# A change to a kernel

A Trainium2 kernel in Tile for eight cores. Each change is traced through the code before it is run; then its result is given, and at the end why.

## The reference

~~~python
import math
import jax, jax.numpy as jnp
from jax import lax
import numpy as np
D_MODEL = 1024
BATCH = 1
SEQ = 1024
DEPTH = 1
D_MIX = D_MODEL
POOL_WINDOWS = (2, 4, 8, 16)
POOL_GROUPS = len(POOL_WINDOWS)
POOL_CH = 64
POOL_WIDTH = POOL_GROUPS * POOL_CH
MAX_WIN = max(POOL_WINDOWS)
HGRN_WIDTH = D_MIX - POOL_WIDTH
HGRN_HEAD_DIM = 128
HGRN_HEADS = HGRN_WIDTH // HGRN_HEAD_DIM
CHUNK = 64
D_FF = 4 * D_MODEL
RMS_EPS = 1e-5
IN_WIDTH = POOL_WIDTH + 4 * HGRN_WIDTH
kernel_name = "hymba_pool_hgrn2_hybrid"
def rms_norm(x, g, eps=RMS_EPS):
    xf = x.astype(jnp.float32)
    y = xf * lax.rsqrt(jnp.mean(xf * xf, axis=-1, keepdims=True) + eps)
    return (y * g.astype(jnp.float32)).astype(x.dtype)
def pool_mixer(u, w, scale):
    B, S, _ = u.shape
    uf = u.astype(jnp.float32)
    c = jnp.cumsum(uf, axis=1)
    cp = jnp.pad(c, ((0, 0), (MAX_WIN, 0), (0, 0)))
    t = jnp.arange(S)
    groups = []
    for gi, win in enumerate(POOL_WINDOWS):
        lo, hi = gi * POOL_CH, (gi + 1) * POOL_CH
        win_sum = c[:, :, lo:hi] - cp[:, MAX_WIN - win:MAX_WIN - win + S, lo:hi]
        cnt = jnp.minimum(t + 1, win).astype(jnp.float32)[None, :, None]
        groups.append(win_sum / cnt - uf[:, :, lo:hi])
    p = jnp.stack(groups, axis=2)
    y = jnp.einsum('bsgc,gcd->bsgd', p, w.astype(jnp.float32)).reshape(B, S, POOL_WIDTH)
    return (y * scale.astype(jnp.float32)).astype(u.dtype)
def _to_chunks(t, B, S):
    return t.reshape(B, S // CHUNK, CHUNK, HGRN_HEADS, HGRN_HEAD_DIM).transpose(1, 0, 3, 2, 4)
def hgrn2_mixer(q_raw, f_raw, i_raw, g_raw, lb, norm_g):
    B, S, _ = q_raw.shape
    z = f_raw.astype(jnp.float32)
    lbf = lb.astype(jnp.float32)
    log_f = jnp.logaddexp(jnp.log(lbf), jnp.log1p(-lbf) + jax.nn.log_sigmoid(z))
    k = (1.0 - lbf) * jax.nn.sigmoid(-z)
    q = jax.nn.silu(q_raw.astype(jnp.float32))
    v = i_raw.astype(jnp.float32)
    qc, kc, vc, fc = (_to_chunks(a, B, S) for a in (q, k, v, log_f))
    causal = jnp.tril(jnp.ones((CHUNK, CHUNK), dtype=bool))[None, None, :, :, None]
    def chunk_step(state, inp):
        qb, kb, vb, lfb = inp
        b = jnp.cumsum(lfb, axis=2)
        diff = jnp.where(causal, b[:, :, :, None, :] - b[:, :, None, :, :], -jnp.inf)
        scores = jnp.einsum('bhtk,bhsk,bhtsk->bhts', qb, kb, jnp.exp(diff))
        o = (jnp.einsum('bhts,bhsv->bhtv', scores, vb)
             + jnp.einsum('bhtk,bhkv->bhtv', qb * jnp.exp(b), state))
        b_last = b[:, :, -1:, :]
        new_state = (jnp.exp(b_last[:, :, 0, :])[..., None] * state
                     + jnp.einsum('bhsk,bhsv->bhkv', kb * jnp.exp(b_last - b), vb))
        return new_state, o
    s0 = jnp.zeros((B, HGRN_HEADS, HGRN_HEAD_DIM, HGRN_HEAD_DIM), jnp.float32)
    _, o = lax.scan(chunk_step, s0, (qc, kc, vc, fc))
    o = o.transpose(1, 0, 3, 2, 4).reshape(B, S, HGRN_HEADS, HGRN_HEAD_DIM)
    o = o * lax.rsqrt(jnp.mean(o * o, axis=-1, keepdims=True) + RMS_EPS)
    o = o.reshape(B, S, HGRN_WIDTH) * norm_g.astype(jnp.float32)
    o = o * jax.nn.silu(g_raw.astype(jnp.float32))
    return o.astype(q_raw.dtype)
def setup_float32(seed: int = 0) -> dict:
    key = jax.random.key(0)
    ks = jax.random.split(key, 12)
    f32 = jnp.float32
    x = jax.random.normal(ks[0], (BATCH, SEQ, D_MODEL), f32)
    norm_mix_g = 1.0 + 0.05 * jax.random.normal(ks[1], (DEPTH, D_MODEL), f32)
    w_in = jax.random.normal(ks[2], (DEPTH, D_MODEL, IN_WIDTH), f32) * D_MODEL ** -0.5
    pool_w = jax.random.normal(ks[3], (DEPTH, POOL_GROUPS, POOL_CH, POOL_CH), f32) * POOL_CH ** -0.5
    pool_scale = 1.0 + 0.1 * jax.random.normal(ks[4], (DEPTH, POOL_WIDTH), f32)
    hgrn_lb_logits = 0.5 * jax.random.normal(ks[5], (DEPTH, HGRN_WIDTH), f32)
    hgrn_norm_g = 1.0 + 0.05 * jax.random.normal(ks[6], (DEPTH, HGRN_WIDTH), f32)
    w_out = jax.random.normal(ks[7], (DEPTH, D_MIX, D_MODEL), f32) * D_MIX ** -0.5
    norm_mlp_g = 1.0 + 0.05 * jax.random.normal(ks[8], (DEPTH, D_MODEL), f32)
    w_up = jax.random.normal(ks[9], (DEPTH, D_MODEL, D_FF), f32) * D_MODEL ** -0.5
    w_down = jax.random.normal(ks[10], (DEPTH, D_FF, D_MODEL), f32) * D_FF ** -0.5
    final_norm_g = 1.0 + 0.05 * jax.random.normal(ks[11], (D_MODEL,), f32)
    return {"x": x, "norm_mix_g": norm_mix_g, "w_in": w_in, "pool_w": pool_w,
            "pool_scale": pool_scale, "hgrn_lb_logits": hgrn_lb_logits,
            "hgrn_norm_g": hgrn_norm_g, "w_out": w_out, "norm_mlp_g": norm_mlp_g,
            "w_up": w_up, "w_down": w_down, "final_norm_g": final_norm_g}
def reference_float32(x, norm_mix_g, w_in, pool_w, pool_scale, hgrn_lb_logits, hgrn_norm_g,
              w_out, norm_mlp_g, w_up, w_down, final_norm_g):
    lb_cum = jnp.cumsum(jax.nn.softmax(hgrn_lb_logits.astype(jnp.float32), axis=0), axis=0)
    lower_bounds = lb_cum - lb_cum[0:1]
    splits = [POOL_WIDTH + j * HGRN_WIDTH for j in range(4)]
    for l in range(DEPTH):
        h = rms_norm(x, norm_mix_g[l])
        u = h @ w_in[l]
        u_pool, q_raw, f_raw, i_raw, g_raw = jnp.split(u, splits, axis=-1)
        y_pool = pool_mixer(u_pool, pool_w[l], pool_scale[l])
        y_hgrn = hgrn2_mixer(q_raw, f_raw, i_raw, g_raw, lower_bounds[l], hgrn_norm_g[l])
        x = x + jnp.concatenate([y_pool, y_hgrn], axis=-1) @ w_out[l]
        h2 = rms_norm(x, norm_mlp_g[l])
        x = x + jnp.square(jax.nn.relu(h2 @ w_up[l])) @ w_down[l]
    return rms_norm(x, final_norm_g)
_drawn_inputs = setup_float32
def setup_float32(seed=0):
    import zlib
    import numpy as np
    out = dict(_drawn_inputs(seed))
    spreads = {}
    factors = {}
    for name, (base, spread) in spreads.items():
        noise = np.random.default_rng([zlib.crc32(name.encode()), seed]).standard_normal(out[name].shape)
        drawn = base * np.exp(spread * noise) if base else spread * noise
        out[name] = __import__('jax').numpy.asarray(drawn.astype(out[name].dtype))
    for name, factor in factors.items():
        out[name] = (out[name] * factor).astype(out[name].dtype)
    return out
def setup_inputs():
    return {k: jnp.asarray(v).astype(jnp.bfloat16) for k, v in setup_float32(0).items()}
def reference(**inputs):
    out = reference_float32(**{k: v.astype(jnp.float32) for k, v in inputs.items()})
    return jax.tree.map(lambda v: v.astype(jnp.bfloat16), out)
~~~

## The kernel

This version passes the check below. Parts that the changes do not touch are left out, as marked.

~~~python
import ml_dtypes
import numpy as np
import concourse.bass as bass
from concourse import mybir
from concourse.libnrt import (
    PhysicalAddress,
    get_dma_mask_from_physical,
    logical_to_physical_core_id,
)
BF = mybir.dt.bfloat16
F32 = mybir.dt.float32
ACT = mybir.ActivationFunctionType
OP = mybir.AluOpType
POOL_ENG = mybir.EngineType.Pool
EPS = 1e-5
def input_shard_spec():
    return {
        "x": (None, ("core_a", "core_b"), None),
        "pool_w": (None, "hbm", None, None),
        "pool_scale": (None, "hbm"),
        "hgrn_norm_g": (None, "hbm"),
        "w_up": (None, None, "hbm"),
        "w_down": (None, None, "hbm"),
    }
def _level_masks():
    s = np.arange(128)[:, None]
    j = np.arange(64)[None, :]
    cols = []
    for l in range(6):
        m = 1 << l
        cols.append((s // (2 * m) == j // m) & (s % (2 * m) < m))
    return np.concatenate(cols + [np.eye(128) > 0], axis=1).astype(ml_dtypes.bfloat16)
def _pool_bands():
    bf = ml_dtypes.bfloat16
    s, t = np.arange(128)[:, None], np.arange(128)[None, :]
    out = np.zeros((8, 128, 576), bf)
    for r in range(8):
        for g in range(2):
            win = ((2, 4), (8, 16))[r % 2][g]
            inside = (s <= t) & (s > t - win)
            cnt = np.minimum(t + 1, win) if r < 2 else np.full_like(t, win)
            first = (inside / cnt - (s == t)).astype(np.float32)
            high = first.astype(bf)
            out[r, :, g * 128 : g * 128 + 128] = high
            out[r, :, 256 + g * 128 : 384 + g * 128] = inside / win - (s == t)
            out[r, :, 512 + g * 16 : 528 + g * 16] = (first - high.astype(np.float32))[:, :16]
            out[r, :, 544 + g * 16 : 560 + g * 16] = ((s - 128 > t - win) / win)[:, :16]
    return out
def _gate(tc, dma, inst, why):
    tc.add_manual_dep(
        dma.ins, inst.ins.name,
        mybir.DependencyInfo(mybir.DependencyClass.Sync, mybir.DependencyReason.DATA), reason=why,
    )
def _peer(arm, rank):
    base = arm.logical - arm.logical % 8
    phys = logical_to_physical_core_id(base + rank, arm.node_id_4, trn_type="TRN2")
    return PhysicalAddress.from_phys(phys), get_dma_mask_from_physical(arm.pa.phys, phys)
def _bits(mask):
    return bin(mask).count("1")
def _low_bits(mask, n):
    picked = [e for e in range(16) if mask >> e & 1][:n]
    assert len(picked) == n
    return sum(1 << e for e in picked)
def kernel(tc, ins, outs):
    nc = tc.nc
# ... lines 66 to 69 left out
    with (
        tc.sbuf_pool(name="wts", bufs=1) as wp,
        tc.sbuf_pool(name="act", bufs=1) as ap,
        tc.sbuf_pool(name="rot", bufs=2) as rp,
        tc.psum_pool(name="psum", bufs=8) as pp,
        tc.manual_schedule(
            engines={mybir.EngineType.PE, mybir.EngineType.Activation, mybir.EngineType.DVE, POOL_ENG}
        ),
    ):
        def bank(shape, dt=F32, name="ps"):
            return pp.tile(shape, dt, name=name, tag="ps")
        warm_in = wp.tile([128, 128], BF, name="warm_in")
        nc.vector.memset(warm_in[:], 1.0)
        def keep_warm(n):
            ps = bank([128, 4, 128], name="warm")
            for _ in range(n):
                nc.tensor.matmul(
                    ps[:], warm_in[:], warm_in[:].unsqueeze(1).broadcast_to([128, 4, 128]), start=True, stop=True
                )
        keep_warm(8)
        xt = ap.tile([128, 2, 1024], BF, name="xt")
        xv = ins["x"][0].rearrange("(t p) d -> p t d", p=128)
        nc.sync.dma_start(out=xt[:, 0], in_=xv[:, 0])
        pid = nc.sync.partition_id()
        ident = wp.tile([128, 128], BF, name="ident_sb")
        nc.scalar.dma_start(out=xt[:, 1], in_=xv[:, 1])
        nc.scalar.preload_act_table_set("sigmoid_and_others")
        nc.scalar.dma_start(out=ident[:], in_=ident_d[:, :])
        gmix = wp.tile([8, 128], BF, name="gmix")
        nc.scalar.dma_start(out=gmix[:], in_=ins["norm_mix_g"].rearrange("o (k p) -> (o k) p", p=128))
        pid_act = nc.scalar.partition_id()
        c_sp = nc.sync.snap(pid & 1)
        o_sp = nc.sync.snap((pid + 1) & 1)
        w_in = wp.tile([128, 8, 1664], BF, name="w_in_sb")
        wv = ins["w_in"][0].rearrange("(k p) c -> p k c", p=128)
        def load_in(dst, base, width):
            nc.sync.dma_start(
                out=w_in[:, :, dst : dst + width], in_=wv[:, :, bass.ds(c_sp * width + base, width)]
            )
        F_, V_, Q_, G_, P_ = 0, 384, 768, 1152, 1536
        for k in (slice(0, 4), slice(4, 8)):
            nc.sync.dma_start(
                out=w_in[:, k, F_ : F_ + 384], in_=wv[:, k, bass.ds(c_sp * 384 + 1024, 384)]
            )
        load_in(Q_, 256, 384)
        load_in(V_, 1792, 384)
        load_in(P_, 0, 128)
        pscale = wp.tile([128, 1], BF, name="pscale")
        nc.sync.dma_start(out=pscale[:], in_=ins["pool_scale"].rearrange("o p -> p o"))
        ghn = wp.tile([128, 3], BF, name="ghn")
        nc.sync.dma_start(out=ghn[:], in_=ins["hgrn_norm_g"].rearrange("o (k p) -> p (o k)", p=128))
        gmlp = wp.tile([128, 4], BF, name="gmlp")
        nc.sync.dma_start(out=gmlp[:], in_=ins["norm_mlp_g"][0, bass.ds(c_sp * 512, 512)].rearrange("(k p) -> p k", p=128))
        load_in(G_, 2560, 384)
        bands = wp.tile([128, 576], BF, name="bands")
        nc.sync.dma_start(out=bands[:], in_=bands_d[bass.ds(pid, 1), :, :].rearrange("o p f -> p (o f)"))
        masks = wp.tile([128, 512], BF, name="masks")
        nc.sync.dma_start(out=masks[:], in_=masks_d[:, :])
        pw = wp.tile([128, 128], BF, name="pw")
        nc.vector.memset(pw[:], 0.0)
        for g in range(2):
            nc.sync.dma_start(out=pw[g * 64 : g * 64 + 64, g * 64 : g * 64 + 64], in_=ins["pool_w"][0, g])
        eps = wp.tile([128, 1], F32, name="eps")
        nc.vector.memset(eps[:], EPS)
        mhalf = wp.tile([128, 1], F32, name="mhalf")
        nc.vector.memset(mhalf[:], -0.5)
        ones = wp.tile([128, 128], BF, name="ones")
        nc.vector.memset(ones[:], 1.0)
        got = ap.tile([128, 3, 388], BF, name="got")
        halo = ap.tile([128, 128], BF, name="halo")
        nc.gpsimd.memset(got[:, :, 0:384], 0.0)
        nc.gpsimd.memset(got[:, :, 384:388], 1.0)
        nc.gpsimd.memset(halo[:], 0.0)
        yT = [ap.tile([128, 4, 128], BF, name=f"yT{t}") for t in range(2)]
        yTo = [ap.tile([128, 4, 128], BF, name=f"yTo{t}") for t in range(2)]
        h2To = [ap.tile([128, 4, 128], BF, name=f"h2To{t}") for t in range(2)]
        sro = ap.tile([128, 2], F32, name="sro")
        aTo = [[ap.tile([128, 8, 128], BF, name=f"aTo{t}{i}") for i in range(2)] for t in range(2)]
        sqo = [ap.tile([128, 1], F32, name=f"sqo{i}") for i in range(3)]
        fin = [ap.tile([128, 4, 2, 512], BF, name=f"fin{t}") for t in range(2)]
        yos = [ap.tile([128, 512], BF, name=f"yo{t}") for t in range(2)]
        shared = [got, halo, *yTo, *h2To, sro, *aTo[0], *aTo[1], *sqo, *fin]
        shared = [b[:] for b in shared]
        collective = tc.collective(replica_groups=[list(range(8))], shared_outs=shared, sems=15)
        cc = collective.__enter__()
        (s_state, s_halo, s_y0, s_y1, s_h0, s_h1, s_r, s_a0, s_a1, s_q0, s_q1, s_q2, s_f0, s_f1, s_f2) = cc.sems
        xo = wp.tile([128, 2, 512], BF, name="xo")
        nc.sync.dma_start(
            out=xo[:], in_=ins["x"][0, :, bass.ds(c_sp * 512, 512)].rearrange("(t p) d -> p t d", p=128)
        )
        w_out = [wp.tile([128, 4, 512], BF, name=f"w_out{i}") for i in range(2)]
        w_up = [wp.tile([128, 4, 2048], BF, name=f"w_up{i}") for i in range(2)]
        w_down = [wp.tile([128, 16, 512], BF, name="w_down0"), None]
        for i, r in enumerate((c_sp, o_sp)):
            own = bass.ds(c_sp * 512, 512)
            nc.sync.dma_start(out=w_out[i][:, 0], in_=ins["w_out"][0, bass.ds(r * 128, 128), own])
            nc.sync.dma_start(
                out=w_out[i][:, 1:4],
                in_=ins["w_out"][0, bass.ds(r * 384 + 256, 384), own].rearrange("(k p) n -> p k n", p=128),
            )
        gfin = wp.tile([128, 512], BF, name="gfin")
        def load_up(i, q, after, width=512):
            cols = slice(int(q * 512), int(q * 512) + width)
            dma = nc.sync.dma_start(
                out=w_up[i][:, :, cols],
                in_=ins["w_up"][0, bass.ds((c_sp, o_sp)[i] * 512, 512), cols].rearrange("(k p) c -> p k c", p=128),
            )
            if after is not None:
                _gate(tc, dma, after, "exchange first")
        def load_down(half, h, after):
            dma = nc.sync.dma_start(
                out=w_down[half][:, h * 8 : h * 8 + 8],
                in_=ins["w_down"][0, bass.ds((c_sp, o_sp)[half] * 2048 + h * 1024, 1024), :].rearrange(
                    "(k p) n -> p k n", p=128
                ),
            )
            _gate(tc, dma, after, "exchange first")
        def sum_sq(src, junk, on_act, ss):
            if on_act:
                nc.scalar.activation(junk, src, ACT.Square, scale=1.0 / 32, accum_out=ss)
            else:
                nc.vector.scalar_tensor_tensor(junk, src, 1.0 / 1024, src, OP.mult, OP.mult, accum_out=ss)
        def rstd_start(s2, add):
            rs = rp.tile([128, 1], F32, name="rs")
            add.tensor_scalar(rs[:], s2[:, 0:1], s2[:, 1:2], EPS, OP.add, OP.add)
            nc.gpsimd.tensor_tensor(rs[:], rs[:], mhalf[:], OP.pow)
            return rs
        def rstd_act(s2):
            rs = rp.tile([128, 1], F32, name="rs")
            nc.scalar.activation(rs[:], s2[:, 1:2], ACT.Ln, bias=s2[:, 2:3])
            nc.scalar.activation(rs[:], rs[:], ACT.Exp, scale=-0.5)
            return rs
        def transpose_in(hn, gain, dst, between=None):
            ps = [bank([128, 3, 128], BF) for _ in range(3)]
            for k in range(8):
                j = (0, 0, 0, 1, 1, 2, 2, 2)[k]
                nc.tensor.transpose(ps[j][:, k - (0, 3, 5)[j]], hn[:, k * 128 : k * 128 + 128], ident[:])
            for k in (slice(0, 3), slice(3, 5)):
                if k.start and between is not None:
                    between()
                n = k.stop - k.start
                nc.vector.tensor_tensor(
                    dst[:, k], ps[k.start // 3][:, :n], gain[:, k].unsqueeze(2).broadcast_to([128, n, 128]), OP.mult
                )
            for k in range(5, 8):
                nc.scalar.activation(dst[:, k], ps[2][:, k - 5], ACT.Copy, scale=gain[:, k : k + 1])
        mix = tc.sbuf_pool(name="mix", bufs=1)
        mp = mix.__enter__()
        gmix32 = wp.tile([128, 8], F32, name="gmix32")
        gmlp32 = wp.tile([128, 4], F32, name="gmlp32")
        pscale32 = wp.tile([128, 1], F32, name="pscale32")
        hT = mp.tile([128, 8, 256], BF, name="hT")
        hns, rss = [], []
        for t in range(2):
            hn = rp.tile([128, 1024], BF, name="hn")
            s2 = rp.tile([128, 2], F32, name="s2")
            sum_sq(xt[:, t, 0:512], hn[:, 0:512], True, s2[:, 0:1])
            sum_sq(xt[:, t, 512:1024], hn[:, 512:1024], False, s2[:, 1:2])
            hns.append(hn)
            rss.append(rstd_start(s2, nc.gpsimd if t else nc.vector))
        ps = bank([128, 8], BF, name="gT")
        nc.tensor.transpose(ps[:], gmix[:], ident[0:8, 0:8])
        nc.scalar.copy(gmix32[:], ps[:])
        keep_warm(1)
        ghn32 = wp.tile([128, 3], F32, name="ghn32")
        nc.vector.tensor_scalar(hns[0][:, 0:512], xt[:, 0, 0:512], rss[0][:], None, OP.mult)
        nc.scalar.activation(hns[0][:, 512:1024], xt[:, 0, 512:1024], ACT.Copy, scale=rss[0][:])
        transpose_in(
            hns[0], gmix32, hT[:, :, 0:128],
            lambda: nc.vector.tensor_scalar(hns[1][:], xt[:, 1], rss[1][:], None, OP.mult),
        )
        def proj_T(off):
            ps = bank([128, 256])
            for k in range(8):
                nc.tensor.matmul(
                    ps[:], w_in[:, k, off : off + 128], hT[:, k], start=(k == 0), stop=(k == 7)
                )
            return ps
        T0 = mp.tile([128, 3, 256], F32, name="T0")
        T0b = mp.tile([128, 3, 256], BF, name="T0b")
        K0 = mp.tile([128, 3, 256], BF, name="K0")
        qr = mp.tile([128, 3, 256], BF, name="qr")
        Q0 = mp.tile([128, 3, 256], BF, name="Q0")
        V = mp.tile([128, 2, 384], BF, name="V")
        G1 = mp.tile([128, 3, 256], BF, name="G1")
        def proj_tok(ps, t, off, width):
            for k in range(8):
                nc.tensor.matmul(
                    ps, hT[:, k, t * 128 : t * 128 + 128], w_in[:, k, off : off + width],
                    start=(k == 0), stop=(k == 7),
                )
        def blocks(x, m, heads=slice(0, 3)):
            return x[:, heads].rearrange("p h t -> p (h t)").rearrange("p (b two m) -> p b two m", two=2, m=m)
        A6 = mp.tile([128, 6, 64], BF, name="A6")
        nc.gpsimd.memset(A6[64:128], 0.0)
        Ts = [mp.tile([128, 3, 256 >> l], F32, name=f"T{l}") if l else T0 for l in range(8)]
        Ks = [mp.tile([128, 3, 256], BF, name=f"K{l}") if l else K0 for l in range(8)]
        Qs = [mp.tile([128, 3, 256], BF, name=f"Q{l}") if l else Q0 for l in range(8)]
        T7 = Ts[7]
        def pair_up(l, eng, heads=slice(0, 3)):
            Tl = blocks(Ts[l], 1, heads)
            eng.tensor_tensor(
                Ts[l + 1][:, heads].rearrange("p h t -> p (h t)"), Tl[:, :, 0, 0], Tl[:, :, 1, 0], OP.mult
            )
        def climb(X, l, side, copy, heads=slice(0, 3)):
            m = 1 << l
            src, dst, Tl = blocks(X[l], m, heads), blocks(X[l + 1], m, heads), blocks(Ts[l], 1, heads)
            nb = src.shape[1]
            copy(dst[:, :, 1 - side], src[:, :, 1 - side])
            nc.vector.tensor_tensor(
                dst[:, :, side], src[:, :, side], Tl[:, :, 1 - side].broadcast_to([128, nb, m]), OP.mult
            )
        act_copy, pool_copy = nc.scalar.copy, nc.gpsimd.tensor_copy
        psF = [bank([128, 256]) for h in range(3)]
        def forget(t, h, k):
            nc.tensor.matmul(
                psF[h][:, t * 128 : t * 128 + 128], w_in[:, k, F_ + h * 128 : F_ + h * 128 + 128],
                hT[:, k, t * 128 : t * 128 + 128], start=(k == 0), stop=(k == 4),
            )
# ... lines 289 to 296 left out
        for h in range(3):
            one = slice(h, h + 1)
            nc.scalar.activation(T0[:, h], psF[h][:], ACT.Sigmoid)
            nc.scalar.activation(K0[:, h], psF[h][:], ACT.Sigmoid, scale=-1.0)
            climb(Ks, 0, 0, pool_copy, one)
            pair_up(0, nc.vector, one)
            pair_up(1, nc.gpsimd, one)
            climb(Ks, 1, 0, pool_copy, one)
        for h in range(3):
            nc.scalar.activation(T0b[:, h], psF[h][:], ACT.Sigmoid)
        nc.scalar.preload_act_table_set("silu_and_others")
        pair_up(2, nc.gpsimd)
        climb(Ks, 2, 0, pool_copy)
        for l in range(3, 7):
            pair_up(l, nc.gpsimd)
        psQ = [proj_T(Q_ + h * 128) for h in range(3)]
        for h in range(3):
            nc.scalar.activation(qr[:, h], psQ[h][:], ACT.Silu)
        climb(Ks, 3, 0, act_copy)
        nc.vector.tensor_tensor(Q0[:], qr[:], T0b[:], OP.mult)
        psV = [bank([128, 384]) for t in range(2)]
        for t in range(2):
            proj_tok(psV[t][:], t, V_, 384)
        pay = ap.tile([128, 516], BF, name="pay")
        u_tok = [mp.tile([128, 128], BF, name="u_tok0")[:], pay[:, 388:516]]
# ... lines 322 to 332 left out
        dT = mp.tile([128, 3, 128], BF, name="dT")
        nc.gpsimd.tensor_tensor(
            dT[:], ident[:].unsqueeze(1).broadcast_to([128, 3, 128]),
            T7[:, :, 1:2].broadcast_to([128, 3, 128]), OP.mult,
        )
        nc.gpsimd.tensor_tensor(pay[:, 384:387], T7[:, :, 0], T7[:, :, 1], OP.mult)
        nc.gpsimd.memset(pay[:, 387:388], 0.0)
        climb(Qs, 3, 1, pool_copy)
        for t in range(2):
            nc.scalar.copy(u_tok[t], psP[:, t])
        KT = mp.tile([128, 6, 128], BF, name="KT")
# ... lines 344 to 348 left out
        U = [None, None]
        U0 = mp.tile([128, 3, 128], BF, name="U0")
        A = [[mp.tile([128, 512], BF, name=f"A{h}{c}") for c in range(2)] for h in range(3)]
        sc = [[None, None] for _ in range(3)]
        def chunk_state(c, h, stop):
            nc.tensor.matmul(
                U[c][:, h], KT[:, c * 3 + h], V[:, c, h * 128 : h * 128 + 128], start=True, stop=stop
            )
        def gate_proj(h):
            ps = proj_T(G_ + h * 128)
            nc.scalar.activation(G1[:, h], ps[:], ACT.Silu)
            if h == 1:
                for g in range(2):
                    nc.scalar.activation(G1[:, g], G1[:, g], ACT.Copy, scale=ghn32[:, g : g + 1])
# ... lines 363 to 375 left out
        def masked(h, c):
            nc.vector.tensor_tensor(A[h][c][:], sc[h][c][:], masks[:], OP.mult)
        psG0 = bank([128, 256])
        def gate0(ks):
            for k in ks:
                nc.tensor.matmul(psG0[:], w_in[:, k, G_ : G_ + 128], hT[:, k], start=(k == 0), stop=(k == 7))
# ... lines 382 to 388 left out
        for arm in tc.SwitchCoreId([POOL_ENG], n=512):
# ... lines 390 to 406 left out
        for arm in tc.SwitchCoreId([POOL_ENG], n=512):
# ... lines 408 to 423 left out
        def load_up_half(i, q, after):
            load_up(i, q, after, 256)
        def after_send(loads):
            sent = nc.gpsimd.memset(rp.tile([1, 1], F32, name="sent")[:], 0.0)
            for load, *args in loads:
                load(*args, sent)
        after_send([(load_up, 0, 0), (load_up, 0, 1), (load_up, 0, 2), (load_up_half, 0, 3)])
        Q8 = mp.tile([128, 3, 128], BF, name="Q8")
# ... lines 432 to 443 left out
        raw = mp.tile([128, 512], BF, name="raw")
# ... lines 445 to 449 left out
        for arm in tc.SwitchCoreId([POOL_ENG], n=512):
            before = arm.logical % 8 // 2
            if before:
                cc.wait_inc(s_state, 4 * before, acquire=[got[:]])
                cc.wait_inc(s_halo, 4, acquire=[halo[:]])
        wj = mp.tile([128, 2, 3], F32, name="wj")
        nc.gpsimd.tensor_copy(wj[:], got[:, 1:3, 384:387])
# ... lines 457 to 474 left out
        pT = mp.tile([128, 256], BF, name="pT")
        part = mp.tile([128, 3, 128], F32, name="state_part")
        S0 = mp.tile([128, 3, 128], BF, name="S0")
# ... lines 478 to 504 left out
        def chunk_state_out(c):
            ps = po[c]
            for h in range(3):
# ... lines 508 to 511 left out
                nc.tensor.matmul(
                    ps[:, h], S0[:, h], Q8[:, h] if c else Qs[7][:, h, 0:128],
                    start=False, stop=True, skip_group_check=True,
                )
            sq = mp.tile([128, 3, 128], BF, name=f"sq{c}")
            nc.scalar.activation(sq[:], ps[:], ACT.Square)
            sqs.append(sq)
        def chunk_norm(c):
            pn = bank([128, 3, 128])
            nc.tensor.matmul(pn[:], ones[:], sqs[c][:], start=True, stop=True)
            rs = mp.tile([128, 3, 128], F32, name=f"rso{c}")
            nc.scalar.activation(rs[:], pn[:], ACT.Ln, scale=1.0 / 128, bias=eps[:])
            rso.append(rs)
        def chunk_rstd(c):
            nc.scalar.activation(rso[c][:], rso[c][:], ACT.Exp, scale=-0.5)
        def chunk_gate(c):
            tok = slice(c * 128, c * 128 + 128)
            og = mp.tile([128, 3, 128], F32, name=f"og{c}")
            nc.vector.tensor_tensor(og[:], po[c][:], G1[:, :, tok], OP.mult)
            ogs.append(og)
        def chunk_y(c):
            nc.vector.tensor_tensor(yT[c][:, 1:4], ogs[c][:], rso[c][:], OP.mult)
        def pair_send(src, dst, sem):
            for arm in tc.SwitchCoreId([POOL_ENG], n=512):
                pa, mask = _peer(arm, (arm.logical % 8) ^ 1)
                assert mask == 0xFFFF
                cc.remote_dma(dst, src, remote_sem=sem, pid=pa.pnc, routing_id=pa.rid, dma_engine_mask=mask)
        po.append(bank([128, 3, 128]))
        chunk_out(0, range(3))
        po.append(bank([128, 3, 128]))
        chunk_state_out(0)
        chunk_out(1, (0,))
        for g in range(2):
            rows, ch = slice(g * 64, g * 64 + 64), slice(g * 64, g * 64 + 64)
            nc.tensor.matmul(
                psB[rows, 0:16], halo[96:128, ch], bands[96:128, 544 + g * 16 : 560 + g * 16],
                start=False, stop=True, skip_group_check=True,
            )
# ... lines 550 to 556 left out
        def pool_y(t):
            nc.vector.tensor_scalar(
                yT[t][:, 0], psY[:, t * 128 : t * 128 + 128], pscale32[:], None, OP.mult
            )
        pool_y(0)
        chunk_out(1, (2,))
        chunk_state_out(1)
        chunk_y(0)
        pair_send(yT[0][:], yTo[0][:], s_y0)
        pool_y(1)
        chunk_gate(1)
        halves = (slice(0, 256), slice(256, 512))
        opss = [[bank([128, 256]) for n in range(2)] for t in range(2)]
        def add_x(t):
            for n in range(2):
                nc.tensor.matmul(
                    opss[t][n][:], ident[:], xo[:, t, halves[n]], start=True, stop=False, skip_group_check=True
                )
        def out_proj(t, i):
            src = (yT, yTo)[i][t]
            for n in range(2):
                for k in range(4):
                    nc.tensor.matmul(
                        opss[t][n][:], src[:, k], w_out[i][:, k, halves[n]],
                        start=False, stop=(i == 1 and k == 3), skip_group_check=True,
                    )
        add_x(0)
# ... lines 584 to 587 left out
        chunk_y(1)
        pair_send(yT[1][:], yTo[1][:], s_y1)
        mix.__exit__(None, None, None)
        late = tc.sbuf_pool(name="late", bufs=1, reuse_waits="tile")
        lp = late.__enter__()
        w_down[1] = lp.tile([128, 16, 512], BF, name="w_down1")
        x1b = [lp.tile([128, 512], BF, name=f"x1b{t}") for t in range(2)]
        h2T = [lp.tile([128, 4, 128], BF, name=f"h2T{t}") for t in range(2)]
        aT = [[lp.tile([128, 8, 128], BF, name=f"aT{t}{i}") for i in range(2)] for t in range(2)]
        x1 = [lp.tile([128, 512], F32, name=f"x1_{t}") for t in range(2)]
        x2 = [lp.tile([128, 512], F32, name=f"x2_{t}") for t in range(2)]
        x2g = [lp.tile([128, 512], F32, name=f"x2g{t}") for t in range(2)]
        junk = lp.tile([128, 512], BF, name="junk")
        ssx = lp.tile([128, 2, 2], F32, name="ssx")
        def residual(t):
            nc.vector.tensor_copy(x1b[t][:, halves[0]], opss[t][0][:])
            nc.scalar.copy(x1b[t][:, halves[1]], opss[t][1][:])
        def residual_T(t):
            ps = [bank([128, 2, 128], BF) for n in range(2)]
            for k in range(4):
                nc.tensor.transpose(ps[k // 2][:, k % 2], x1b[t][:, k * 128 : k * 128 + 128], ident[:])
            nc.vector.tensor_tensor(
                h2T[t][:, 0:2], ps[0][:], gmlp32[:, 0:2].unsqueeze(2).broadcast_to([128, 2, 128]), OP.mult
            )
            for k in (2, 3):
                nc.scalar.activation(h2T[t][:, k], ps[1][:, k - 2], ACT.Copy, scale=gmlp32[:, k : k + 1])
            pair_send(h2T[t][:], h2To[t][:], (s_h0, s_h1)[t])
        def keep_x1(t):
            for n in range(2):
                nc.scalar.activation(
                    junk[:, halves[n]], opss[t][n][:], ACT.Square, scale=1.0 / 32, accum_out=ssx[:, t, n : n + 1]
                )
                nc.vector.tensor_copy(x1[t][:, halves[n]], opss[t][n][:])
        def up(ps, t, g, i):
            for q in range(4):
                f = g * 4 + q
                for k in range(4):
                    nc.tensor.matmul(
                        ps[:, q], w_up[i][:, k, f * 128 : f * 128 + 128], (h2T, h2To)[i][t][:, k],
                        start=(i == 0 and q == 0 and k == 0), stop=(i == 1 and q == 3 and k == 3),
                        skip_group_check=True,
                    )
        def up_bank():
            return bank([128, 4, 128], name="up")
        def relu_sq(t, g, ps):
            r = rp.tile([128, 4, 128], F32, name="r", bufs=2)
            nc.scalar.activation(r[:], ps[:], ACT.Relu)
            g2 = g % 2 * 4
            nc.vector.tensor_tensor(aT[t][g // 2][:, g2 : g2 + 4], r[:], r[:], OP.mult)
            if g % 2:
                pair_send(aT[t][g // 2][:], aTo[t][g // 2][:], (s_a0, s_a1)[t])
        def up_all(t, g):
            ps = up_bank()
            for i in range(2):
                up(ps, t, g, i)
            relu_sq(t, g, ps)
        after_send([(load_up_half, 0, 3.5), (load_up, 1, 0)])
        cc.wait_inc(s_y0, 16, acquire=[yTo[0][:]])
        cc.wait_inc(s_y1, 16, acquire=[yTo[1][:]])
        out_proj(0, 1)
        residual(0)
# ... lines 649 to 659 left out
        sr = lp.tile([128, 2], F32, name="sr")
        nc.vector.tensor_tensor(sr[:], ssx[:, :, 0], ssx[:, :, 1], OP.add)
        for g in (1, 2, 3):
            pss.append(up_bank())
            up(pss[g], 0, g, 0)
        cc.wait_inc(s_h0, 16, acquire=[h2To[0][:]])
        pair_send(sr[:], sro[:], s_r)
        cc.wait_inc(s_h1, 16, acquire=[h2To[1][:]])
        for g in range(4):
            up(pss[g], 0, g, 1)
            relu_sq(0, g, pss[g])
            if g == 1:
                after_send([(load_down, 0, 1)])
        after_send([(load_down, 1, 0), (load_down, 1, 1)])
        nc.sync.dma_start(
            out=gfin[:], in_=ins["final_norm_g"][bass.ds(c_sp * 512, 512)].unsqueeze(0).broadcast_to([128, 512])
        )
        for g in range(3):
            up_all(1, g)
        cc.wait_inc(s_r, 16, acquire=[sro[:]])
        ms = lp.tile([128, 2], F32, name="ms")
        r2 = lp.tile([128, 2], F32, name="r2")
        r2s = lp.tile([128, 1], F32, name="r2s")
        nc.vector.scalar_tensor_tensor(ms[:], sr[:], EPS, sro[:], OP.add, OP.add)
        nc.vector.reciprocal(r2[:], ms[:])
        nc.vector.tensor_scalar(r2s[:], r2[:, 1:2], 1.0 / 32, None, OP.mult)
        cc.wait_inc(s_a0, 32, acquire=[b[:] for b in aTo[0]])
        most, rest = slice(0, 256), slice(256, 512)
        x1r = [lp.tile([128, 256], BF, name=f"x1r{i}") for i in range(2)]
        nc.vector.tensor_scalar(x1r[0][:], x1[1][:, rest], ms[:, 1:2], None, OP.mult)
        nc.vector.scalar_tensor_tensor(x1r[1][:], x1[1][:, rest], ms[:, 1:2], x1r[0][:], OP.mult, OP.subtract)
        def down(ps, t, cols, i, first=None):
            if first is not None:
                for n in range(2):
                    nc.tensor.matmul(ps[:], ident[:], first[n][:], start=(n == 0), stop=False, skip_group_check=True)
            for q in range(2):
                for k in range(8):
                    nc.tensor.matmul(
                        ps[:], (aT, aTo)[i][t][q][:, k], w_down[i][:, q * 8 + k, cols],
                        start=(first is None and i == 0 and q == 0 and k == 0),
                        stop=(i == 1 and q == 1 and k == 7), skip_group_check=True,
                    )
        def add_x1(t, ps, cols):
            nc.vector.scalar_tensor_tensor(
                x2[t][:, cols], ps[:], r2[:, t : t + 1], x1[t][:, cols], OP.mult, OP.add
            )
        def times_gain(t, cols):
            nc.vector.tensor_tensor(x2g[t][:, cols], x2[t][:, cols], gfin[:, cols], OP.mult)
        def to_rank0(t, near, far):
            for arm in tc.SwitchCoreId([POOL_ENG], n=512):
                me = arm.logical % 8
                if me:
                    pa, mask = _peer(arm, 0)
                    cc.remote_dma(
                        fin[t][:, me // 2, me % 2], yos[t][:], remote_sem=near if me < 4 else far,
                        pid=pa.pnc, routing_id=pa.rid, dma_engine_mask=mask,
                    )
        def final_rstd(last, bias):
            rs = rp.tile([128, 1], F32, name="rs")
            nc.scalar.activation(rs[:], last, ACT.Ln, bias=bias)
            nc.scalar.activation(rs[:], rs[:], ACT.Exp, scale=-0.5)
            return rs
        full = slice(0, 512)
        ss = [rp.tile([128, 1], F32, name=f"ss{i}", bufs=1) for i in range(3)]
        sb = [rp.tile([128, 1], F32, name=f"sb{i}", bufs=1) for i in range(3)]
        ps = bank([128, 512])
        for i in range(2):
            down(ps, 0, full, i)
        add_x1(0, ps, full)
        sum_sq(x2[0][:], junk[:], True, ss[0][:])
        pair_send(ss[0][:], sqo[0][:], s_q0)
        nc.vector.tensor_scalar(sb[0][:], ss[0][:], EPS, None, OP.add)
        times_gain(0, full)
        up_all(1, 3)
        cc.wait_inc(s_q0, 16, acquire=[sqo[0][:]])
        rs0 = final_rstd(sqo[0][:], sb[0][:])
        nc.vector.tensor_scalar(yos[0][:], x2g[0][:], rs0[:], None, OP.mult)
        to_rank0(0, s_f0, s_f0)
        cc.wait_inc(s_a1, 32, acquire=[b[:] for b in aTo[1]])
        ps = bank([128, 256])
        psr = bank([128, 256])
        down(ps, 1, most, 0)
        down(psr, 1, rest, 0, x1r)
        down(ps, 1, most, 1)
        add_x1(1, ps, most)
        sum_sq(x2[1][:, most], junk[:, most], True, ss[1][:])
        pair_send(ss[1][:], sqo[1][:], s_q1)
        times_gain(1, most)
        cc.wait_inc(s_q1, 16, acquire=[sqo[1][:]])
        nc.vector.tensor_scalar(sb[1][:], ss[1][:], sqo[1][:], EPS, OP.add, OP.add)
        down(psr, 1, rest, 1)
        nc.scalar.activation(junk[:, rest], psr[:], ACT.Square, scale=r2s[:], accum_out=ss[2][:])
        pair_send(ss[2][:], sqo[2][:], s_q2)
        sums_sent = nc.gpsimd.memset(rp.tile([1, 1], F32, name="sent")[:], 0.0)
        nc.vector.tensor_scalar(sb[2][:], ss[2][:], sb[1][:], None, OP.add)
        nc.vector.scalar_tensor_tensor(x2g[1][:, rest], psr[:], r2[:, 1:2], gfin[:, rest], OP.mult, OP.mult)
        cc.wait_inc(s_q2, 16, acquire=[sqo[2][:]])
        rs1 = final_rstd(sqo[2][:], sb[2][:])
        nc.vector.tensor_scalar(yos[1][:, 0:320], x2g[1][:, 0:320], rs1[:], None, OP.mult)
        nc.scalar.activation(yos[1][:, 320:512], x2g[1][:, 320:512], ACT.Copy, scale=rs1[:])
        to_rank0(1, s_f1, s_f2)
        for arm in tc.SwitchCoreId([POOL_ENG], n=512):
            if arm.logical % 8 == 0:
                cc.wait_inc(s_f0, 80, acquire=[fin[0][:]])
                cc.wait_inc(s_f1, 48, acquire=[fin[1][:, 0:2]])
                cc.wait_inc(s_f2, 32, acquire=[fin[1][:, 2:4]])
        collective.__exit__(None, None, None)
        late.__exit__(None, None, None)
        ov = out[0].rearrange("(g t p) d -> p g t d", g=4, t=2)
        def write(dst, src):
            return nc.sync.dma_start(out=dst, in_=src, cond=(pid == 0))
        nc.scalar.dma_start(
            out=ov[:, 2:4, 1], in_=fin[1][:, 2:4].rearrange("p g a b -> p g (a b)"), cond=(pid_act == 0)
        )
        for t in range(2):
            write(ov[:, 0, t, 0:512], yos[t][:])
            write(ov[:, 0, t, 512:1024], fin[t][:, 0, 1])
            for gs in (slice(1, 2), slice(2, 4))[: 2 - t]:
                dma = write(ov[:, gs, t], fin[t][:, gs].rearrange("p g a b -> p g (a b)"))
                if t == 0 and gs.start == 2:
                    _gate(tc, dma, sums_sent, "the last sums first")
~~~

## The check

Each version is built for the chip and then run in the instruction-level simulator with its race detector on. The run must end, and the outputs must be finite and agree with the reference within bounds. A version can fail by a data race, a semaphore race, a deadlock, NaN or inf, wrong values, a read of memory that it has not written, or a refusal by the build. The simulator fills memory that was never written with NaN and refuses most reads of bytes that still belong to an earlier tile. Tile gives a tile its slot at its first write; tiles of one tag take their slots in the order in which the code first writes them, while other ready work may be reordered; a deadlock over slots is found when the kernel is built. The race detector takes semaphore waits and drains, with what follows from them, as order. Queue order serves between TensorE's matmuls and transposes, except in the row-tile case below; on another engine it does not order a compute instruction's write after an earlier compute instruction's read, whatever the distance. It also counts as data races, when nothing orders them, two engines on one PSUM bank and 32-partition quadrant, reads included; two matmuls from different row tiles of one tiling mode into one bank and quadrant; and two Pool instructions in which different Q7 cores both read or both write the same 16 partitions, the cores being counted from each operand's start partition. A wait on an engine's compute instruction covers its earlier compute instructions. Most reads of SBUF or PSUM bytes last written under another tensor's name are refused, padding included.

## Change 1, to the kernel above

~~~diff
--- before.py
+++ after.py
@@ -146,13 +146,19 @@
         sro = ap.tile([128, 2], F32, name="sro")
         aTo = [[ap.tile([128, 8, 128], BF, name=f"aTo{t}{i}") for i in range(2)] for t in range(2)]
         sqo = [ap.tile([128, 1], F32, name=f"sqo{i}") for i in range(3)]
-        fin = [ap.tile([128, 4, 2, 512], BF, name=f"fin{t}") for t in range(2)]
-        yos = [ap.tile([128, 512], BF, name=f"yo{t}") for t in range(2)]
-        shared = [got, halo, *yTo, *h2To, sro, *aTo[0], *aTo[1], *sqo, *fin]
+        fin0 = ap.tile([128, 4, 2, 512], BF, name="fin0")
+        fin1 = ap.tile([128, 4, 2, 256], BF, name="fin1")
+        fin2 = ap.tile([128, 4, 2, 258], BF, name="fin2")
+        nc.gpsimd.memset(fin1[:], 0.0)
+        nc.gpsimd.memset(fin2[:, :, :, 256:258], 0.0)
+        yos0 = ap.tile([128, 512], BF, name="yos0")
+        early = ap.tile([128, 256], BF, name="early")
+        final = ap.tile([128, 258], BF, name="final")
+        shared = [got, halo, *yTo, *h2To, sro, *aTo[0], *aTo[1], *sqo, fin0, fin1, fin2]
         shared = [b[:] for b in shared]
-        collective = tc.collective(replica_groups=[list(range(8))], shared_outs=shared, sems=15)
+        collective = tc.collective(replica_groups=[list(range(8))], shared_outs=shared, sems=16)
         cc = collective.__enter__()
-        (s_state, s_halo, s_y0, s_y1, s_h0, s_h1, s_r, s_a0, s_a1, s_q0, s_q1, s_q2, s_f0, s_f1, s_f2) = cc.sems
+        (s_state, s_halo, s_y0, s_y1, s_h0, s_h1, s_r, s_a0, s_a1, s_q0, s_q1, s_q2, s_e, s_f0, s_f1, s_f2) = cc.sems
         xo = wp.tile([128, 2, 512], BF, name="xo")
         nc.sync.dma_start(
             out=xo[:], in_=ins["x"][0, :, bass.ds(c_sp * 512, 512)].rearrange("(t p) d -> p t d", p=128)
@@ -705,20 +711,44 @@
             )
         def times_gain(t, cols):
             nc.vector.tensor_tensor(x2g[t][:, cols], x2[t][:, cols], gfin[:, cols], OP.mult)
-        def to_rank0(t, near, far):
+        def to_rank0(dst, src, near, far):
             for arm in tc.SwitchCoreId([POOL_ENG], n=512):
                 me = arm.logical % 8
                 if me:
                     pa, mask = _peer(arm, 0)
                     cc.remote_dma(
-                        fin[t][:, me // 2, me % 2], yos[t][:], remote_sem=near if me < 4 else far,
+                        dst[:, me // 2, me % 2], src[:], remote_sem=near if me < 4 else far,
                         pid=pa.pnc, routing_id=pa.rid, dma_engine_mask=mask,
                     )
-        def final_rstd(last, bias):
-            rs = rp.tile([128, 1], F32, name="rs")
-            nc.scalar.activation(rs[:], last, ACT.Ln, bias=bias)
-            nc.scalar.activation(rs[:], rs[:], ACT.Exp, scale=-0.5)
-            return rs
+        def early_to_rank0():
+            for arm in tc.SwitchCoreId([POOL_ENG], n=512):
+                me = arm.logical % 8
+                pa, mask = _peer(arm, me ^ 1)
+                pa0, mask0 = _peer(arm, 0)
+                far = me >= 4
+                mine = _low_bits(mask & ~mask0 if far else mask, 4)
+                sends = [
+                    bass.RemoteDMATransfer(
+                        dma_engine_mask=mine, srcs=[ss[1][:]],
+                        dsts=[bass.Dst(sqo[1][:], rid=pa.rid, pnc=pa.pnc, write_sem=s_q1.sem)],
+                        alu_op=bass.HOSTGEN_ALU_COPY,
+                    )
+                ]
+                if me:
+                    sends.append(
+                        bass.RemoteDMATransfer(
+                            dma_engine_mask=_low_bits(mask0 & ~mine, 8 if far else 12), srcs=[early[:]],
+                            dsts=[
+                                bass.Dst(fin1[:, me // 2, me % 2], rid=pa0.rid, pnc=pa0.pnc, write_sem=s_e.sem)
+                            ],
+                            alu_op=bass.HOSTGEN_ALU_COPY,
+                        )
+                    )
+                cc.remote_dma_fused(sends)
+        def final_rstd(last, bias, rs):
+            ln = rp.tile([128, 1], F32, name="rs")
+            nc.scalar.activation(ln[:], last, ACT.Ln, bias=bias)
+            nc.scalar.activation(rs, ln[:], ACT.Exp, scale=-0.5)
         full = slice(0, 512)
         ss = [rp.tile([128, 1], F32, name=f"ss{i}", bufs=1) for i in range(3)]
         sb = [rp.tile([128, 1], F32, name=f"sb{i}", bufs=1) for i in range(3)]
@@ -732,9 +762,10 @@
         times_gain(0, full)
         up_all(1, 3)
         cc.wait_inc(s_q0, 16, acquire=[sqo[0][:]])
-        rs0 = final_rstd(sqo[0][:], sb[0][:])
-        nc.vector.tensor_scalar(yos[0][:], x2g[0][:], rs0[:], None, OP.mult)
-        to_rank0(0, s_f0, s_f0)
+        rs0 = rp.tile([128, 1], F32, name="rs0", bufs=1)
+        final_rstd(sqo[0][:], sb[0][:], rs0[:])
+        nc.vector.tensor_scalar(yos0[:], x2g[0][:], rs0[:], None, OP.mult)
+        to_rank0(fin0, yos0, s_f0, s_f0)
         cc.wait_inc(s_a1, 32, acquire=[b[:] for b in aTo[1]])
         ps = bank([128, 256])
         psr = bank([128, 256])
@@ -743,9 +774,9 @@
         down(ps, 1, most, 1)
         add_x1(1, ps, most)
         sum_sq(x2[1][:, most], junk[:, most], True, ss[1][:])
-        pair_send(ss[1][:], sqo[1][:], s_q1)
-        times_gain(1, most)
-        cc.wait_inc(s_q1, 16, acquire=[sqo[1][:]])
+        nc.vector.tensor_tensor(early[:], x2[1][:, most], gfin[:, most], OP.mult)
+        early_to_rank0()
+        cc.wait_inc(s_q1, 4, acquire=[sqo[1][:]])
         nc.vector.tensor_scalar(sb[1][:], ss[1][:], sqo[1][:], EPS, OP.add, OP.add)
         down(psr, 1, rest, 1)
         nc.scalar.activation(junk[:, rest], psr[:], ACT.Square, scale=r2s[:], accum_out=ss[2][:])
@@ -754,27 +785,43 @@
         nc.vector.tensor_scalar(sb[2][:], ss[2][:], sb[1][:], None, OP.add)
         nc.vector.scalar_tensor_tensor(x2g[1][:, rest], psr[:], r2[:, 1:2], gfin[:, rest], OP.mult, OP.mult)
         cc.wait_inc(s_q2, 16, acquire=[sqo[2][:]])
-        rs1 = final_rstd(sqo[2][:], sb[2][:])
-        nc.vector.tensor_scalar(yos[1][:, 0:320], x2g[1][:, 0:320], rs1[:], None, OP.mult)
-        nc.scalar.activation(yos[1][:, 320:512], x2g[1][:, 320:512], ACT.Copy, scale=rs1[:])
-        to_rank0(1, s_f1, s_f2)
+        rs1 = final[:, 256:258].bitcast(F32)
+        final_rstd(sqo[2][:], sb[2][:], rs1)
+        nc.vector.tensor_scalar(final[:, 0:256], x2g[1][:, rest], rs1, None, OP.mult)
+        to_rank0(fin2, final, s_f1, s_f2)
+        nc.vector.tensor_scalar(fin2[:, 0, 0, 0:256], x2g[1][:, rest], rs1, None, OP.mult)
+        nc.scalar.activation(fin1[:, 0, 0], early[:], ACT.Copy, scale=rs1)
         for arm in tc.SwitchCoreId([POOL_ENG], n=512):
             if arm.logical % 8 == 0:
-                cc.wait_inc(s_f0, 80, acquire=[fin[0][:]])
-                cc.wait_inc(s_f1, 48, acquire=[fin[1][:, 0:2]])
-                cc.wait_inc(s_f2, 32, acquire=[fin[1][:, 2:4]])
+                cc.wait_inc(s_f0, 80, acquire=[fin0[:]])
+                cc.wait_inc(s_e, 68, acquire=[fin1[:]])
+                cc.wait_inc(s_f1, 48, acquire=[fin2[:, 0:2]])
+                cc.wait_inc(s_f2, 32, acquire=[fin2[:, 2:4]])
         collective.__exit__(None, None, None)
         late.__exit__(None, None, None)
         ov = out[0].rearrange("(g t p) d -> p g t d", g=4, t=2)
         def write(dst, src):
             return nc.sync.dma_start(out=dst, in_=src, cond=(pid == 0))
-        nc.scalar.dma_start(
-            out=ov[:, 2:4, 1], in_=fin[1][:, 2:4].rearrange("p g a b -> p g (a b)"), cond=(pid_act == 0)
-        )
-        for t in range(2):
-            write(ov[:, 0, t, 0:512], yos[t][:])
-            write(ov[:, 0, t, 512:1024], fin[t][:, 0, 1])
-            for gs in (slice(1, 2), slice(2, 4))[: 2 - t]:
-                dma = write(ov[:, gs, t], fin[t][:, gs].rearrange("p g a b -> p g (a b)"))
-                if t == 0 and gs.start == 2:
-                    _gate(tc, dma, sums_sent, "the last sums first")
+        def write_tile1(dma_start, cols, src, cond):
+            gs, c = cols
+            for a in range(2):
+                dma_start(
+                    out=ov[:, gs, 1, a * 512 + c.start : a * 512 + c.stop], in_=src[:, gs, a, 0:256], cond=cond
+                )
+        write(ov[:, 0, 0, 0:512], yos0[:])
+        write(ov[:, 0, 0, 512:1024], fin0[:, 0, 1])
+        for gs in (slice(1, 2), slice(2, 4)):
+            dma = write(ov[:, gs, 0], fin0[:, gs].rearrange("p g a b -> p g (a b)"))
+            if gs.start == 2:
+                _gate(tc, dma, sums_sent, "the last sums first")
+        near, far = slice(0, 2), slice(2, 4)
+        write_tile1(nc.sync.dma_start, (near, rest), fin2, pid == 0)
+        write_tile1(nc.scalar.dma_start, (far, rest), fin2, pid_act == 0)
+        for g, c in ((0, 1), (1, 0), (1, 1), (2, 0), (2, 1), (3, 0), (3, 1)):
+            rs = fin2[:, g, c, 256:258].bitcast(F32)
+            if g == 3:
+                nc.scalar.activation(fin1[:, g, c], fin1[:, g, c], ACT.Copy, scale=rs)
+            else:
+                nc.vector.tensor_scalar(fin1[:, g, c], fin1[:, g, c], rs, None, OP.mult)
+        write_tile1(nc.sync.dma_start, (near, most), fin1, pid == 0)
+        write_tile1(nc.scalar.dma_start, (far, most), fin1, pid_act == 0)
~~~

### Trace

1. Hunks, in the diff's order.
 - Buffers: `fin`/`yos` become `fin0` [128,4,2,512], `fin1` [128,4,2,256], `fin2` [128,4,2,258], `yos0`, `early` [128,256] and `final` [128,258], all bf16. Pool memsets `fin1` and the last two columns of each `fin2` slot. `shared` lists the three `fin`s.
 - Semaphores: 15 become 16; `s_e` is new.
 - `to_rank0` takes a destination and a source. `early_to_rank0` is new. `final_rstd` writes into a given AP and keeps the logarithm under the name `rs`.
 - Tile 0: `rs0` is its own one-slot tile; `yos0` goes to `fin0`.
 - Tile 1, first 256 columns: `early` is sent unscaled, fused with the `ss[1]` exchange; the `s_q1` wait drops from 16 to 4; `times_gain(1, most)` goes.
 - Tile 1, last 256 columns: `final` carries them plus the fp32 rstd in columns 256:258. Rank 0 waits for `s_e` at 68.
 - Output: `fin2` is written out, `fin1` is scaled in place, then written out.

2. Engine masks and counts. Do 4 and 68 match the increments? The old code asserts `mask == 0xFFFF` for a pair, and its `s_f0` count of 80 is 3·16 + 4·8, so near ranks reach rank 0 over 16 engines and far ranks over 8.
 - Rank 1: `mine` is the low 4 of 16; `mask0 & ~mine` has 12 bits, and 12 are taken.
 - Rank 4: `mask & ~mask0` has 8 bits, of which 4 are taken; `mask0 & ~mine` keeps all 8, and 8 are taken.
 - Rank 7 repeats rank 4. Rank 0 sends only `ss[1]`.
 No `assert len(picked) == n` trips, and the two masks of one fused call are disjoint. `s_e` gets 3·12 + 4·8 = 68, exactly the wait. Each `s_q1` gets 4 from its only sender. The Trainium skill's DMA page says that participating engines each post a +1 after their data; a wait for the full sum therefore covers every sender.

3. Can 12 engines carry 128 partitions? 128 is not divisible by 12. The skill's rule on choosing k concerns ordinary DGE copies; for this fused transfer with an explicit mask it does not say how rows are shared. The constant 68 requires every masked engine to post. This remains a builder behaviour that the printed lines do not show. The rank-0 arm also calls `_peer(arm, 0)` on itself, but only `mask0` would be used, and `far` is false there; the helper's body shows no refusal.

4. Is there a mixture of increments on any semaphore? `s_e` has one wait at the total, on rank 0 only. `s_f1` gets 3·16 = 48 and `s_f2` gets 4·8 = 32, unchanged because `to_rank0` still uses the full masks. `s_f0` still totals 80. No partial threshold is met by a different sender's increments.

5. Who writes `fin0`? Ranks 1 to 7 fill slots (0,1) to (3,1). Slot (0,0) is never written, and the output reads `yos0`, `fin0[:, 0, 1]`, `fin0[:, 1:2]` and `fin0[:, 2:4]`. Nothing touches (0,0). On other ranks these DMAs are conditional on `pid == 0`.

6. Who writes `fin1` and `fin2` before each read?
 - Rank 0: the remote sends fill seven slots of each. `nc.scalar.activation(fin1[:, 0, 0], early[:], ...)` fills `fin1` (0,0), and the DVE fills `fin2[:, 0, 0, 0:256]`. Every slot that `write_tile1` reads is complete.
 - Rank 5: nothing arrives, yet the scaling loop runs unconditionally. It reads `fin1` slots, zeros from `nc.gpsimd.memset(fin1[:], 0.0)`, and `fin2[:, g, c, 256:258]`, zeros from the second memset. The bitcast gives 0.0, and 0·0 is 0. So no NaN fill is met.
 The memsets precede `collective.__enter__()` and the buffers are in `shared`, the same arrangement by which `got` receives remote data over an initial memset.

7. Do rank 0's local writes race with arriving ones? Slot (0,0) of `fin1` occupies bytes 0–511; (0,1) starts at 512. In `fin2` the local write covers bytes 0–511, the next slot starts at 516. No sender has `me == 0`. The bytes are disjoint. The acquires then cover `fin1[:]`, `fin2[:, 0:2]` and `fin2[:, 2:4]` before the final loop.

8. Alignment and legality. `final[:, 256:258]` starts at byte 512. A `fin2` slot starts at multiples of 516, so each rstd starts at 516n + 512, a multiple of 4. The skill's SBUF page asks for element alignment; fp32 holds. Row lengths 258 and 2064 are even, so the fp32 view has whole steps. A [128,1] fp32 scale on VectorE and ScalarE is legal. The in-place scalings name identical input and output.

9. Does carrying fp32 bits in a bf16 tensor raise NaN? The lower half of an rstd can look like a bf16 NaN to something that interprets it. The remote send uses a copy, `to_rank0` performs no arithmetic, and the only computing reads are through `.bitcast(F32)`. The output takes `src[:, gs, a, 0:256]`, excluding the pair. The values survive as bits; a finiteness test applied to raw DMA bytes would be the only way to trip, and no printed line shows one.

10. Arithmetic. `early` is x2·gain for the first 256 columns, rounded to bf16; multiplying by each sender's rstd gives the reference up to a second bf16 rounding. For slot (2,1), rank 5's rstd comes from `fin2[:, 2, 1, 256:258]`, matching `me // 2, me % 2`. `final` takes `rest` of `x2g[1]`, written with gain just before. `x2g[1][:, most]` is no longer written and no longer read.

11. Sources of sends. `early`, `final`, `yos0` and `ss[1]` are each written before their sends and not rewritten. `final` is sent after both its parts: `final_rstd` writes 256:258, then the DVE writes 0:256. ACT's later read of `early` is read against read.

12. Order and slots. The `rs` tag has two slots; each logarithm is consumed by the next activation, so release is immediate. Rank 0's `s_e` wait needs the others' `early_to_rank0`, which occurs before their `s_q1` wait and needs nothing from rank 0's final waits. The pair waits for `s_q1` each follow that rank's own send. No cycle appears.

13. Output order and conditions. Near and far `rest` writes read `fin2`; the loop only reads its last columns. `fin1` slots 0 to 2 are scaled by DVE and slot 3 by ACT, before both `most` writes; the cross-engine dependencies go through tracked tiles. For a = 1, `rest` fills columns 768–1023 and `most` 512–767; with a = 0 the whole 1024 is covered once. `pid` serves sync and `pid_act` scalar. The `_gate` on `sums_sent` is retained.

14. Space changes from 18432 bytes for the old buffers to about 18.5 KB, plus a small `rs0`; the total cannot be formed from the printed lines.

15. Weighing. The riskiest new access is the unconditional read of `fin1` and the `fin2` tails on ranks that receive nothing; the two memsets close it, and the acquires at 68, 48 and 32 close it on rank 0. Remaining doubt, in order: a 12-engine split of 128 rows in the fused send, then fp32 bits travelling as bf16. Neither is shown to fail, so a pass is forecast.

Verdict before the run: it passes the check (chance of passing: 71 in 100).

### Result

The version produced NaN or inf.

~~~text
concourse.bass_interp.WorkerFailure: Worker process crashed during simulation: 5 (exit code 1), 6 (exit code 1)
Worker 5 raised bass_rust.NonfiniteError: final_184 has 1 nan elements, 0.0030281007751937986%
(The other workers' errors are in this exception's `raised`, and on stderr.)
~~~

## Trying a fix

Worker 5 reports 1 NaN element in `final_184`, which is 0.0030281% of 33024 = 128·258 elements. The access is thus the whole `final` tile counted as bf16, as `to_rank0(fin2, final, s_f1, s_f2)` reads it. `final_rstd` writes an fp32 rstd into columns 256:258; its low 16 bits are mantissa bits and can spell a bf16 NaN. Step 9 named that pattern but assumed that a copy never interprets it. The line that set it off is `final = ap.tile([128, 258], BF, name="final")`; `fin2` has the same slip. The repair tried here gives the packet a dtype in which all its words are finite. Typed fp32, two finite bf16 values form a finite word, because the upper one supplies the exponent, and the rstd stays itself. Typing both tiles covers source and destination.

~~~diff
--- before.py
+++ after.py
@@ -149,10 +149,10 @@
         fin0 = ap.tile([128, 4, 2, 512], BF, name="fin0")
         fin1 = ap.tile([128, 4, 2, 256], BF, name="fin1")
-        fin2 = ap.tile([128, 4, 2, 258], BF, name="fin2")
+        fin2 = ap.tile([128, 4, 2, 129], F32, name="fin2")
         nc.gpsimd.memset(fin1[:], 0.0)
-        nc.gpsimd.memset(fin2[:, :, :, 256:258], 0.0)
+        nc.gpsimd.memset(fin2[:, :, :, 128:129], 0.0)
         yos0 = ap.tile([128, 512], BF, name="yos0")
         early = ap.tile([128, 256], BF, name="early")
-        final = ap.tile([128, 258], BF, name="final")
+        final = ap.tile([128, 129], F32, name="final")
         shared = [got, halo, *yTo, *h2To, sro, *aTo[0], *aTo[1], *sqo, fin0, fin1, fin2]
         shared = [b[:] for b in shared]
@@ -786,9 +786,9 @@
         nc.vector.scalar_tensor_tensor(x2g[1][:, rest], psr[:], r2[:, 1:2], gfin[:, rest], OP.mult, OP.mult)
         cc.wait_inc(s_q2, 16, acquire=[sqo[2][:]])
-        rs1 = final[:, 256:258].bitcast(F32)
+        rs1 = final[:, 128:129]
         final_rstd(sqo[2][:], sb[2][:], rs1)
-        nc.vector.tensor_scalar(final[:, 0:256], x2g[1][:, rest], rs1, None, OP.mult)
+        nc.vector.tensor_scalar(final[:, 0:128].bitcast(BF), x2g[1][:, rest], rs1, None, OP.mult)
         to_rank0(fin2, final, s_f1, s_f2)
-        nc.vector.tensor_scalar(fin2[:, 0, 0, 0:256], x2g[1][:, rest], rs1, None, OP.mult)
+        nc.vector.tensor_scalar(fin2[:, 0, 0, 0:128].bitcast(BF), x2g[1][:, rest], rs1, None, OP.mult)
         nc.scalar.activation(fin1[:, 0, 0], early[:], ACT.Copy, scale=rs1)
         for arm in tc.SwitchCoreId([POOL_ENG], n=512):
@@ -816,8 +816,9 @@
                 _gate(tc, dma, sums_sent, "the last sums first")
         near, far = slice(0, 2), slice(2, 4)
-        write_tile1(nc.sync.dma_start, (near, rest), fin2, pid == 0)
-        write_tile1(nc.scalar.dma_start, (far, rest), fin2, pid_act == 0)
+        fin2b = fin2[:].bitcast(BF)
+        write_tile1(nc.sync.dma_start, (near, rest), fin2b, pid == 0)
+        write_tile1(nc.scalar.dma_start, (far, rest), fin2b, pid_act == 0)
         for g, c in ((0, 1), (1, 0), (1, 1), (2, 0), (2, 1), (3, 0), (3, 1)):
-            rs = fin2[:, g, c, 256:258].bitcast(F32)
+            rs = fin2[:, g, c, 128:129]
             if g == 3:
                 nc.scalar.activation(fin1[:, g, c], fin1[:, g, c], ACT.Copy, scale=rs)
~~~

Every word of the packet is now finite in the dtype in which it is sent, and the bf16 views name only the 256 output columns. A slot keeps its 516 bytes, so space, offsets, engine masks and counts stay the same. The new risk is the narrowing `.bitcast(BF)`, above all on the four-dimensional `fin2`, since only widening casts were printed. The 68 increments on `s_e` may still hide a second fault. Both weigh less than the evidence for the cure. Chance of passing: 80 in 100.

The patched version passed the check.

The pass confirms that the bf16 reading of the rstd was the fault; the patched version was not run on a chip. Each slot keeps the same bytes, so the patch only quiets the check. It gives up nothing of the change, and no run tested the retyping of `fin2` alone. Two readings need correction. The message names no access, so the send is inferred; the error of worker 6 is not printed. `fin2b = fin2[:].bitcast(BF)` views all 258 columns; `0:256` in `write_tile1` cuts it.

## Why change 1 failed

The finiteness check goes by the dtype of the view through which the bytes are read; the send reads `final` without a bitcast, so there it is the declared bf16. Before the change, `fin` and `yos` held only bf16 outputs, and the rstd stayed in the fp32 tile `rs`. On a chip the copy moves the bits and every computing read uses fp32, so only the checker objects.

The trace in hindsight. Step 9 reached the place and closed it wrongly. It named the remaining trip, a finiteness test "applied to raw DMA bytes", and left it because "no printed line shows one", although the check lists NaN or inf among the failures.

The chance could have been estimated. The low half is a bf16 NaN if bits 7 to 14 are all ones and bits 0 to 6 are not all zero: 254 of 65536 patterns, about one half expected over the 128 rows of a core. Over the seven cores that send `final` that makes about three and a half, even though the two cores of a pair compute nearly equal rstds. Step 15 ranked this doubt second, below the 12-engine split of step 3. The patched version keeps that split and passed, so it was no fault in the simulator. The counts in steps 2, 4, 8 and 14 recount correctly.

To carry over. When an fp32 value is packed into a bf16 tile through a bitcast, check whether its low 16 bits can form a bf16 NaN or inf in any read, a copy's or a DMA's included, that takes them through a bf16 view, and estimate the chance over all rows and cores; reading the whole packet through an fp32 view, and through bf16 views only the bf16 columns, keeps finite data finite.
